# A change to a kernel

A Trainium2 kernel in Tile for eight cores. Each change is traced through the code before it is run; then its result is given, and at the end why.

## The inputs

From the reference program:

~~~python
D_MODEL = 1024
BATCH = 1
SEQ = 2048
DEPTH = 2
GRID_W = 64
CTX_LEN = 256
N_MIXERS = 2
N_A = (DEPTH + 1) // 2
N_B = DEPTH // 2
N_HEADS = 8
NOPE_DIM = 128
ROPE_DIM = 64
V_DIM = 128
Q_LORA = 384
KV_LORA = 256
ATTN_W = N_HEADS * V_DIM
MLA_IN = Q_LORA + KV_LORA + ROPE_DIM + ATTN_W
ROPE_BASE = 10000.0
Q_BLOCK = 128
CONV_W = D_MODEL
CONV_K = 31
CONV_PAD = CONV_K // 2
EPS = 1e-6
kernel_name = "hybrid_mla_conformer_prefix_dit"
_drawn_inputs = setup_float32
def setup_float32(seed: int = 0) -> dict:
    key = jax.random.key(0)
    ks = iter(jax.random.split(key, 32))
    f32 = jnp.float32
    def nrm(shape, scale):
        return jax.random.normal(next(ks), shape, f32) * scale
    d = D_MODEL
    return {
        "x": nrm((BATCH, SEQ, d), 1.0),
        "c": nrm((BATCH, d), 1.0),
        "ctx": nrm((BATCH, CTX_LEN, d), 1.0),
        "c_ctx": nrm((d,), 1.0),
        "w_mod": nrm((DEPTH, d, 3 * d), 0.3 * d ** -0.5),
        "b_mod": nrm((DEPTH, 3 * d), 0.01),
        "g_pre": 1.0 + nrm((DEPTH, d), 0.02),
        "g_post": 1.0 + nrm((DEPTH, d), 0.02),
        "mla_w_in": nrm((N_A, d, MLA_IN), d ** -0.5),
        "mla_g_q": 1.0 + nrm((N_A, Q_LORA), 0.02),
        "mla_w_uq": nrm((N_A, Q_LORA, N_HEADS * (NOPE_DIM + ROPE_DIM)), Q_LORA ** -0.5),
        "mla_g_kv": 1.0 + nrm((N_A, KV_LORA), 0.02),
        "mla_w_ukv": nrm((N_A, KV_LORA, N_HEADS * (NOPE_DIM + V_DIM)), KV_LORA ** -0.5),
        "mla_w_o": nrm((N_A, ATTN_W, d), ATTN_W ** -0.5),
        "cv_w_in": nrm((N_B, d, 3 * CONV_W), d ** -0.5),
        "cv_w_dw": nrm((N_B, CONV_K, 1, CONV_W), CONV_K ** -0.5),
        "cv_b_dw": nrm((N_B, CONV_W), 0.01),
        "cv_g_ln": 1.0 + nrm((N_B, CONV_W), 0.02),
        "cv_b_ln": nrm((N_B, CONV_W), 0.01),
        "cv_w_o": nrm((N_B, CONV_W, d), CONV_W ** -0.5),
    }
def setup_float32(seed=0):
    import zlib
    import numpy as np
    out = dict(_drawn_inputs(seed))
    spreads = {}
    factors = {'ctx': 5.01,
     'c_ctx': 3.106,
     'b_mod': 3.262,
     'g_pre': 8.0,
     'g_post': 8.0,
     'mla_g_q': 8.0,
     'mla_g_kv': 8.0,
     'cv_b_dw': 46.778,
     'cv_g_ln': 35.909,
     'cv_b_ln': 64.0}
    for name, (base, spread) in spreads.items():
        noise = np.random.default_rng([zlib.crc32(name.encode()), seed]).standard_normal(out[name].shape)
        drawn = base * np.exp(spread * noise) if base else spread * noise
        out[name] = __import__('jax').numpy.asarray(drawn.astype(out[name].dtype))
    for name, factor in factors.items():
        out[name] = (out[name] * factor).astype(out[name].dtype)
    return out
def setup_inputs():
    return {k: jnp.asarray(v).astype(jnp.bfloat16) for k, v in setup_float32(0).items()}
~~~

## The kernel

This version passes the check below. Parts that the changes do not touch are left out, as marked.

~~~python
import math
import numpy as np
import concourse.bass as bass
from concourse import mybir
from concourse.libnrt import PhysicalAddress
from concourse.replica_groups import get_dma_mask_from_physical, logical_to_physical_core_id
ACT = mybir.ActivationFunctionType
ALU = mybir.AluOpType
AX = mybir.AxisListType
BF = mybir.dt.bfloat16
F16 = mybir.dt.float16
F32 = mybir.dt.float32
CORES = ("core_a", "core_b", "hbm")
GROUPS = [list(range(8))]
EPS = 1e-6
NT = 320
def input_shard_spec():
    return {
        "ctx": (None, CORES, None),
        "w_mod": (None, None, CORES),
        "b_mod": (None, CORES),
        "mla_w_uq": (None, None, CORES),
        "mla_w_ukv": (None, None, CORES),
    }
def phys_of(logical, node):
    return PhysicalAddress.from_phys(logical_to_physical_core_id(logical, node), node_id=node)
def _rope_tables():
    half = 32
    freqs = (1.0 / (10000.0 ** (np.arange(0, half, 2, dtype=np.float32) / half))).astype(np.float32)
    t = np.arange(2048)
    rows = (t // 64).astype(np.float32)
    cols = (t % 64).astype(np.float32)
    ar = rows[None, :] * freqs[:, None]
    ac = cols[None, :] * freqs[:, None]
    cos = np.concatenate([np.cos(ar), np.cos(ar), np.cos(ac), np.cos(ac)], 0)
    sin = np.concatenate([-np.sin(ar), np.sin(ar), -np.sin(ac), np.sin(ac)], 0)
    return np.concatenate([cos, sin], 0).astype(np.float16)
def kernel(tc, ins, outs):
# ... lines 39 to 56 left out
    u_dram = nc.dram_tensor("u_scratch", [1024, 288], F16, kind="Internal")
    wd_dram = nc.dram_tensor("wd_scratch", [1024, 32], BF, kind="Internal")
    pool_cm = tc.sbuf_pool(name="sb", bufs=1)
    psum_cm = tc.psum_pool(name="ps", bufs=1)
    with pool_cm as sb, psum_cm as ps:
        cur = [0]
        def alloc(shape, dt, name, at=None):
            n = mybir.dt.size(dt)
            for s in shape[1:]:
                n *= s
            n = (n + 31) // 32 * 32
            if at is None:
                off = cur[0]
                cur[0] += n
            else:
                off = at[0]
                at[0] += n
            return sb.tile(shape, dt, name=name, offset=off)
        banks = [ps.tile([128, 512], F32, name=f"bank{i}") for i in range(8)]
# ... lines 76 to 88 left out
        twos = alloc([128, 1], BF, "twos")
        gg1bc = alloc([128, 1024], F16, "gg1bc")
        xT = alloc([128, 8, NT], BF, "xT")
        sg = alloc([128, 8, 288], F16, "sg")
# ... lines 93 to 98 left out
        ot = alloc([128, 8, 288], F16, "ot")
        small = alloc([128, 64], F32, "small")
        wst = alloc([128, 32], F32, "wst")
        mhalf = alloc([128, 1], F32, "mhalf")
# ... lines 103 to 142 left out
        on = [alloc([128, 128], F16, f"on{i}", r2b) for i in range(2)]
# ... lines 144 to 162 left out
        dgr = alloc([128, 2, 3, 128], F16, "dgr", r2c)
        x1tok = alloc([128, 2, 1024], F16, "x1tok", r2c)
        usb = alloc([128, 8, 288], F16, "usb", r2c)
        usig = alloc([128, 2, 288], F16, "usig", r2c)
        ush = alloc([128, 8, 4, 264], F16, "ush", r2c)
        gs = [alloc([128, 8, 128], F16, f"gs{b}", r2c) for b in range(2)]
        cT = [alloc([128, 8, 128], F16, f"cT{b}", r2c) for b in range(2)]
        csq = [alloc([128, 8, 128], BF, f"csq{b}", r2c) for b in range(2)]
        mu16 = [alloc([128, 128], F16, f"mu{b}", r2c) for b in range(2)]
        rl = [alloc([128, 128], F16, f"rl{b}", r2c) for b in range(2)]
        lst = [alloc([128, 8], F32, f"lst{b}", r2c) for b in range(2)]
        dgl = [alloc([128, 2, 128], F16, f"dgl{b}", r2c) for b in range(2)]
        z = [alloc([128, 8, 128], F16, f"z{b}", r2c) for b in range(2)]
        dg = alloc([128, 8, 128], F16, "dg", r2c)
        yf = alloc([128, 2, 1024], F32, "yf", [r2_start])
        pieces = [(t, 256 * i, 256) for t in range(2) for i in range(4)]
        outsb = [alloc([128, n], BF, f"outsb{q}", r2c) for q, (t, c0, n) in enumerate(pieces)]
        r2d = [cur[0]]
        every = [alloc([128, 8, n], BF, f"every{q}", r2d) for q, (t, c0, n) in enumerate(pieces)]
        E_ = mybir.EngineType
        order_cm = tc.manual_schedule(engines={E_.PE, E_.DVE, E_.Activation, E_.SP, E_.Pool})
        with order_cm:
# ... lines 185 to 195 left out
            nc.scalar.preload_act_table_set("silu_and_others")
            nc.gpsimd.dma_start(out=vrow[0:8, :], in_=ins["g_pre"][0].rearrange("(k n) -> k n", n=128))
            nc.gpsimd.dma_start(out=bmt[:], in_=ins["b_mod"][:, :].unsqueeze(0))
            for i, ap in enumerate([ins["g_pre"][1], ins["g_post"][0], ins["cv_b_dw"][0], ins["cv_g_ln"][0], ins["cv_b_ln"][0]]):
                nc.gpsimd.dma_start(out=vrow[8 * i + 8:8 * i + 16, :], in_=ap.rearrange("(k n) -> k n", n=128))
            nc.gpsimd.dma_start(out=vrow[48:51, :], in_=ins["mla_g_q"][0].rearrange("(k n) -> k n", n=128))
            nc.gpsimd.dma_start(out=vrow[51:53, :], in_=ins["mla_g_kv"][0].rearrange("(k n) -> k n", n=128))
            nc.gpsimd.dma_start(out=vrow[53:61, :], in_=ins["g_post"][1].rearrange("(k n) -> k n", n=128))
            nc.vector.memset(ones[:], 1.0)
            nc.vector.memset(twos[:], 2.0)
            nc.vector.memset(eps[:], EPS)
            nc.gpsimd.memset(mhalf[:], -0.5)
            nc.vector.memset(small[:, 0:3], 1024.0)
            nc.vector.memset(v[:, :, 128:129], 1.0)
            nc.vector.memset(wdT[:], 0.0)
# ... lines 211 to 216 left out
            def modulation(l, wm, ns):
                for i in range(3):
                    o = mps[:, i * 2:i * 2 + ns]
                    for k in range(8):
                        nc.tensor.matmul(o, lhsT=wm[:, k, 128 * i:128 * i + 128], rhs=csil[:, k, 0:ns], start=k == 0, stop=False)
                    nc.tensor.matmul(o, lhsT=bmt[0:1, l, 128 * i:128 * i + 128], rhs=ones[0:1, 0:ns], start=False, stop=True)
            def gather(dst, src, pattern):
                with tc.collective(replica_groups=GROUPS, shared_outs=[dst], sems=1) as cc:
                    (recv,) = cc.sems
                    inc = cc.remote_dma_broadcast_einops(dst, src, remote_sem=recv, repeat=pattern)
                    cc.wait_inc(recv, inc, acquire=[dst])
            def rstd(out, src, tmp, n):
                nc.scalar.activation(tmp, src, ACT.Ln, bias=eps[0:tmp.shape[0], :], scale=1.0 / n)
                nc.scalar.activation(out, tmp, ACT.Exp, scale=-0.5)
# ... lines 231 to 234 left out
            for k in (0, 4):
                nc.gpsimd.memset(win[0:1, k, 0:1], 0.0)
            nc.sync.dma_start(out=win[:, 0:4, :], in_=w[:, 0:4, 0:704])
            nc.sync.dma_start(out=win[:, 4:8, :], in_=w[:, 4:8, 0:704])
# ... lines 239 to 243 left out
            nc.sync.dma_start(out=tq[:], in_=tq_d[:, :])
            nc.scalar.activation(xn[:, 0, :].bitcast(BF), xin[:, 0, :], ACT.Square, accum_out=small[:, 0:1])
            nc.vector.tensor_tensor_reduce(xn[:, 1, 0:512].bitcast(BF), xin[:, 1, 0:512], xin[:, 1, 0:512], 1.0, 0.0, ALU.mult, ALU.add, small[:, 3:4])
            nc.scalar.activation(xn[:, 1, 512:1024].bitcast(BF), xin[:, 1, 512:1024], ACT.Square, accum_out=small[:, 1:2])
            nc.vector.tensor_tensor_reduce(lsq[0:64].rearrange("p a n -> p (a n)")[:, 0:1024], xin[0:64, 2, :], xin[0:64, 2, :], 1.0, 0.0, ALU.mult, ALU.add, small[0:64, 2:3])
            nc.gpsimd.tensor_tensor(small[:, 1:2], small[:, 1:2], small[:, 3:4], op=ALU.add)
            rstd(small[:, 8:10], small[:, 0:2], small[:, 4:6], 1024)
            rstd(small[0:64, 10:11], small[0:64, 2:3], small[0:64, 6:7], 1024)
            xdg = xn[:, 2, 0:384].rearrange("p (t n) -> p t n", n=128)
            for t in range(2):
                nc.vector.tensor_scalar(xdg[:, t, :], ident[:], small[:, 8 + t:9 + t], None, op0=ALU.mult)
            nc.vector.tensor_scalar(xdg[0:64, 2, 0:64], ident[0:64, 0:64], small[0:64, 10:11], None, op0=ALU.mult)
            vps = banks[6][:].bitcast(BF)
            nc.tensor.transpose(vps[:, 0:8], vrow[0:8, :], identb[0:8, 0:8])
# ... lines 258 to 263 left out
            a_x, a_c, gg0, a1 = (coef[:, 8 * i:8 * i + 8] for i in range(4))
            nc.vector.scalar_tensor_tensor(a_x, m0[:, 8:16, 0], 1.0, G_PRE0, op0=ALU.add, op1=ALU.mult)
            nc.vector.scalar_tensor_tensor(a_c, m0[:, 8:16, 1], 1.0, G_PRE0, op0=ALU.add, op1=ALU.mult)
            side = banks[4][:].rearrange("p (k n) -> p k n", n=64)
            kvps = [banks[6][:, 0:288], banks[5][:, 0:288]]
            def kv_mm(k):
                for j in range(2):
                    nc.tensor.matmul(kvps[j], lhsT=win[:, k, 384 + 128 * j:512 + 128 * j], rhs=h[:, k, 32:320], start=k == 0, stop=k == 7)
            def x_cols(k):
                bk = banks[k % 4]
                ks = slice(128 * k, 128 * k + 128)
                for t in range(2):
                    nc.tensor.matmul(bk[:, 128 * t:128 * t + 128], lhsT=xin[:, t, ks], rhs=xdg[:, t, :], start=True, stop=True)
                if k in (0, 2, 7):
                    nc.vector.tensor_scalar(h[:, k, 32:288], bk[:, 0:256], a_x[:, k:k + 1], m0[:, k, 0:1], op0=ALU.mult, op1=ALU.add)
                else:
                    nc.scalar.activation(h[:, k, 32:288], bk[:, 0:256], ACT.Identity, bias=m0[:, k, 0:1], scale=a_x[:, k:k + 1])
# ... lines 281 to 285 left out
            nc.vector.tensor_tensor(h[:, :, 288:320], side[:, :, 32:64], a_c.unsqueeze(2).to_broadcast([128, 8, 32]), op=ALU.mult)
            nc.vector.tensor_tensor(h[:, :, 288:320], h[:, :, 288:320], m0[:, 0:8, 1].unsqueeze(2).to_broadcast([128, 8, 32]), op=ALU.add)
            for k in range(4, 8):
                x_cols(k)
            for k in range(4):
                kv_mm(k)
            nc.vector.tensor_tensor(h[:, :, 0:32], side[:, :, 0:32], a_x.unsqueeze(2).to_broadcast([128, 8, 32]), op=ALU.mult)
            nc.vector.tensor_tensor(h[:, :, 0:32], h[:, :, 0:32], m0[:, 0:8, 0].unsqueeze(2).to_broadcast([128, 8, 32]), op=ALU.add)
            def rotate(eng, wt, s0, d0):
                src = wt[:, :, s0:s0 + 64].rearrange("p k (a b i) -> p k a b i", a=2, b=2)
                dst = wt[:, :, d0:d0 + 64].rearrange("p k (a b i) -> p k a b i", a=2, b=2)
                return src, dst
# ... lines 298 to 305 left out
            def cq_mm(j, k):
                nc.tensor.matmul(cqps[j], lhsT=win[:, k, 128 * j:128 * j + 128], rhs=h[:, k, 32:288], start=k == 0, stop=k == 7)
# ... lines 308 to 335 left out
            def gate_mm(m):
                gp = banks[4 + m % 4][:, 0:288]
                for k in range(8):
                    nc.tensor.matmul(gp, lhsT=wing[:, k, 128 * m:128 * m + 128], rhs=h[:, k, 0:288], start=k == 0, stop=k == 7)
                return gp
            def gate_act(m):
                nc.scalar.activation(sg[:, m, :], banks[4 + m % 4][:, 0:288], ACT.Silu)
# ... lines 343 to 354 left out
            for ap in [wm1[0:1, 0, 0:1], wing[0:1, 0, 512:513]]:
                nc.gpsimd.memset(ap, 0.0)
            for b in range(2):
                nc.vector.tensor_copy(dst[:, :, :, b, :], src[:, :, :, 1 - b, :])
# ... lines 359 to 368 left out
            SC = 1.0 / math.sqrt(192.0)
            kv_f = kvall[:].rearrange("p c r f -> p c (r f)")
            cq_f = cqall[:].rearrange("p c r f -> p c (r f)")
            kchunks = [(0, 512), (512, 512), (1024, 512), (1536, 512), (2048, 256)]
            for i, (c0, n) in enumerate(kchunks):
                bk = banks[i % 4][:, 0:n]
                for c in range(2):
                    nc.tensor.matmul(bk, lhsT=ukv[:, c, 0:128], rhs=kv_f[:, c, c0:c0 + n], start=c == 0, stop=c == 1)
                nc.scalar.copy(kn[:, c0:c0 + n], bk)
            def queries(i, bks):
                c0 = 512 * i
                for c in range(3):
                    nc.tensor.matmul(bks[0][:], lhsT=uq[:, c, 0:128], rhs=cq_f[:, c, c0:c0 + 512], start=c == 0, stop=c == 2)
                nc.scalar.activation(qn[:, c0:c0 + 512], bks[0][:], ACT.Copy, scale=SC)
                for c in range(3):
                    nc.tensor.matmul(bks[1][:], lhsT=uq[:, c, 128:256], rhs=cq_f[:, c, c0:c0 + 512], start=c == 0, stop=c == 2)
                nc.vector.tensor_tensor(qr[:, c0:c0 + 512], bks[1][:], tq[:, c0:c0 + 512], op=ALU.mult)
            for i in range(5):
                bk = banks[4 + i % 4]
# ... lines 388 to 402 left out
            def chunk(i, j, use):
                c0, n = kchunks[j]
                bk = banks[ring[0] % 7]
                ring[0] += 1
                use.append(bk)
                qs = slice(128 * i, 128 * i + 128)
                nc.tensor.matmul(bk[:, 0:n], lhsT=qn[:, qs], rhs=kn[:, c0:c0 + n], start=True, stop=False)
                nc.tensor.matmul(bk[:, 0:n], lhsT=qr[:, qs], rhs=kr[:, c0:c0 + n], start=False, stop=True)
                nc.vector.reduce_max(mx[i % 4][:, j:j + 1], bk[:, 0:n], axis=AX.X)
            def values(i, c_lo, c_hi):
                pt = ptr[i % 3]
                for c in range(c_lo, c_hi):
                    nc.tensor.matmul(obank[:, 0:129], lhsT=pt[:, c, :], rhs=v[:, c, :], start=c == 0, stop=c == 17)
                if c_hi == 18:
                    m = mx[i % 4]
                    m = mx[i % 4]
                    nc.vector.reciprocal(m[:, 6:7], obank[:, 128:129])
                    nc.vector.tensor_scalar(on[i % 2][:], obank[:, 0:128], m[:, 6:7], None, op0=ALU.mult)
            def turn(t, otp=otp):
                nc.tensor.transpose(otp, on[t % 2][:], ident[:])
                r, o = t // 2, 32 + 128 * (t % 2)
                nc.scalar.copy(osend[:, r, o:o + 128], otp)
                if t % 2 == 1 and r < 7:
                    nc.gpsimd.tensor_copy(osend[:, r + 1, 0:16], osend[:, r, 272:288])
                if t % 2 == 0 and r > 0:
                    nc.gpsimd.tensor_copy(osend[:, r - 1, 16:32], osend[:, r, 32:48])
            def head(i):
                use = []
# ... lines 431 to 444 left out
            def softmax(i, use):
                p = pt_[i % 2]
                for (c0, n), bk in zip(kchunks, use):
                    nc.scalar.activation(p[:, c0:c0 + n], bk[:, 0:n], ACT.Exp, bias=mx[i % 4][:, 5:6])
                if i < 15:
                    nc.sync.dma_start_transpose(out=ptr[i % 3][:], in_=p[:])
                    nc.sync.dma_start(out=cwin[:, i // 2, 1024 * (i % 2):1024 * (i % 2) + 1024], in_=cw[:, i // 2, 1024 * (i % 2):1024 * (i % 2) + 1024])
                    if i % 2 == 1:
                        nc.sync.dma_start(out=wo[:, i // 2, :], in_=wow[:, i // 2, :])
            def ring_pair():
                ring[0] += 2
                return [banks[(ring[0] - 2) % 7], banks[(ring[0] - 1) % 7]]
            def side_work():
                modulation(1, wm1, 1)
                nc.vector.tensor_copy(msend1[:, 0:3], mps[:, 0:6].rearrange("p (i s) -> p i s", s=2)[:, :, 0])
                nc.vector.memset(msend1[:, 3:4], 0.0)
                wps = obank[:].bitcast(BF)
                for m in range(8):
                    nc.tensor.transpose(wps[:, m * 32:m * 32 + 31], wd[0:31, 128 * m:128 * m + 128], identb[0:31, 0:31])
                nc.vector.tensor_copy(wdT[:, :, 0:31], wps[:, 0:256].rearrange("p (m t) -> p m t", t=32)[:, :, 0:31])
                nc.gpsimd.dma_start(out=wd_dram[:, :].rearrange("(m p) t -> p m t", p=128), in_=wdT[:])
                for s in range(4):
                    for g in range(4):
                        nc.gpsimd.dma_start(out=wv[32 * s:32 * s + 32, :, g, :], in_=wd_dram[:, 8 * s:8 * s + 8].rearrange("(m g c) j -> g c m j", g=4, c=32)[g])
                nc.gpsimd.tensor_tensor(
                    wc[:],
                    i32m[:].unsqueeze(1).to_broadcast([128, 256, 32]),
                    wv[:].rearrange("p m g j -> p (m g j)").unsqueeze(2).to_broadcast([128, 256, 32]),
                    op=ALU.mult,
                )
            for i in range(16):
                use = head(i)
                if i < 3:
                    queries(i + 1, ring_pair())
                if i == 1:
                    side_work()
                softmax(i, use)
            nc.sync.dma_start(out=cwin[:, 7, 1024:2048], in_=cw[:, 7, 1024:2048])
            nc.sync.dma_start(out=wo[:, 7, :], in_=wow[:, 7, :])
            nc.sync.dma_start(out=xin2[:, 0:2, :], in_=xd[bass.ds(pid * 256, 256), :].rearrange("(t p) n -> p t n", p=128))
            nc.sync.dma_start(out=xin2[0:16, 2, :], in_=xd[bass.ds((pid * 256 + 2032) % 2048, 16), :])
            nc.sync.dma_start(out=xin2[16:32, 2, :], in_=xd[bass.ds((pid * 256 + 256) % 2048, 16), :])
            def flip(j):
                c0, n = kchunks[j]
                bk = banks[ring[0] % 7][:].bitcast(F16)
                ring[0] += 1
                for c in range(n // 128):
                    nc.tensor.transpose(bk[:, 128 * c:128 * c + 128], pt_[1][:, c0 + 128 * c:c0 + 128 * c + 128], ident[:])
                nc.vector.tensor_copy(ptr[15 % 3][:, c0 // 128:(c0 + n) // 128, :], bk[:, 0:n].rearrange("p (c q) -> p c q", q=128))
            def gate_late(m):
                gp = banks[ring[0] % 7][:, 0:288]
                ring[0] += 1
                for k in range(8):
                    nc.tensor.matmul(gp, lhsT=wing[:, k, 128 * m:128 * m + 128], rhs=h[:, k, 0:288], start=k == 0, stop=k == 7)
                nc.scalar.activation(sg[:, m, :], gp, ACT.Silu)
            def values_late(t, bk):
                for c in range(18):
                    nc.tensor.matmul(bk[:, 0:129], lhsT=ptr[t % 3][:, c, :], rhs=v[:, c, :], start=c == 0, stop=c == 17)
                m = mx[t % 4]
                nc.vector.reciprocal(m[:, 6:7], bk[:, 128:129])
                nc.vector.tensor_scalar(on[t % 2][:], bk[:, 0:128], m[:, 6:7], None, op0=ALU.mult)
            gate_late(4)
            values(13, 0, 18)
            flip(0)
            flip(1)
            turn(13)
            flip(2)
            flip(3)
            flip(4)
            late = ring_pair()
            values_late(15, late[0])
            values_late(14, late[1])
            turn(15)
            turn(14, late[0][:].bitcast(F16)[:, 512:640])
            gate_late(5)
            gate_late(6)
            for t in range(3):
                np_ = 128 if t < 2 else 32
                xb = banks[ring[0] % 7][:].bitcast(BF)
                ring[0] += 1
                for k in range(8):
                    nc.tensor.transpose(xb[:, k * np_:(k + 1) * np_], xin2[0:np_, t, 128 * k:128 * k + 128], identb[0:np_, 0:np_])
                pv = xb[:, 0:8 * np_].rearrange("p (k n) -> p k n", k=8)
                if t < 2:
                    nc.vector.tensor_copy(xT[:, :, 32 + 128 * t:160 + 128 * t], pv)
                else:
                    nc.vector.tensor_copy(xT[:, :, 0:32], pv)
            gate_late(7)
            nc.scalar.preload_act_table_set("natural_log_exp_and_others")
            with tc.collective(replica_groups=GROUPS, shared_outs=[ot[:], mall1[:]], sems=2) as cc:
                ra, rb = cc.sems
                ia = cc.remote_dma_broadcast_einops(ot[:], osend[:], remote_sem=ra, rearrange="R p S f -> S p R f")
                ib = cc.remote_dma_broadcast_einops(mall1[:], msend1[:], remote_sem=rb, repeat="R p f -> S p R f")
                cc.wait_inc(ra, ia, acquire=[ot[:]])
                cc.wait_inc(rb, ib, acquire=[mall1[:]])
            nc.gpsimd.memset(cwing[0:1, 0, 0:1], 0.0)
            nc.gpsimd.memset(cwo[0:1, 0, 0:1], 0.0)
            nc.sync.dma_start(out=cwing[:], in_=cw[:, :, 2048:3072])
            nc.sync.dma_start(out=cwo[:], in_=ins["cv_w_o"][0].rearrange("(k p) n -> p k n", p=128))
            for k in range(8):
                nc.vector.tensor_tensor(og[:, k, :], ot[:, k, :], sg[:, k, :], op=ALU.mult)
            TOK = [(32, 128), (160, 128), (0, 32)]
            def power(out, src):
                nc.gpsimd.tensor_tensor(out, src, mhalf[:].to_broadcast(list(src.shape)), op=ALU.pow)
            def y_mm(ms, k):
                for m in ms:
                    nc.tensor.matmul(banks[m % 4][:, 0:288], lhsT=wo[:, k, 128 * m:128 * m + 128], rhs=og[:, k, :], start=k == 0, stop=k == 7)
            def y_sq(m):
                nc.scalar.activation(yg2[:, m % 4, :], yg[:, m, :], ACT.Square)
            def y_out(m):
                yp = banks[m % 4][:, 0:288]
                nc.scalar.activation(ysq[:, m % 4, :], yp, ACT.Square, scale=1.0 / 32)
                nc.vector.tensor_scalar(yg[:, m, :], yp, gg0[:, m:m + 1], None, op0=ALU.mult)
                if m >= 1:
                    y_sq(m - 1)
                nc.vector.tensor_tensor(xy[:, m % 4, :], yg[:, m, :], xT[:, m, 0:288], op=ALU.mult)
            def y_sum_sq(m):
                for i, (c, n) in enumerate(TOK):
                    nc.tensor.matmul(banks[5][:, i:i + 1], lhsT=ysq[:, m % 4, c:c + 128], rhs=ones[:, 0:1], start=m == 0 and i == 0, stop=m == 7 and i == 2)
            def y_sum(m):
                for i, (c, n) in enumerate(TOK):
                    nc.tensor.matmul(banks[6][:, i:i + 1], lhsT=yg2[:, m % 4, c:c + 128], rhs=ones[:, 0:1], start=m == 0 and i == 0, stop=False)
                for i, (c, n) in enumerate(TOK):
                    nc.tensor.matmul(banks[6][:, 3 + i:4 + i], lhsT=xy[:, m % 4, c:c + 128], rhs=twos[:], start=False, stop=m == 7 and i == 2)
            def diag(col, slot, i):
                n = TOK[i][1]
                nc.vector.tensor_scalar(dgr[:, slot, i, 0:n], ident[:, 0:n], wst[:, col + i:col + i + 1], None, op0=ALU.mult)
            def spread(slot, bank, dst):
                for i, (c, n) in enumerate(TOK):
                    nc.tensor.matmul(bank[:, c:c + n], lhsT=ones[:], rhs=dgr[:, slot, i, 0:n], start=True, stop=True)
                nc.scalar.copy(dst[:], bank[:, 0:288])
            m1 = mall1[:, :, 0:3]
            m1c = coef[:, 40:64]
            nc.vector.tensor_copy(m1c.rearrange("p (r i) -> p r i", i=3), m1)
            nc.vector.scalar_tensor_tensor(a1, m1c[:, 8:16], 1.0, G_PRE1, op0=ALU.add, op1=ALU.mult)
            nc.vector.tensor_tensor(m1c[:, 16:24], m1c[:, 16:24], G_POST1, op=ALU.mult)
            for k in range(8):
                nc.gpsimd.tensor_scalar(dg[:, k, :], ident[:], m1c[:, 16 + k:17 + k], None, op0=ALU.mult)
            for k in range(8):
                y_mm((0, 1, 2), k)
            for m in range(3):
                y_out(m)
            for k in range(8):
                y_mm((3,), k)
            y_out(3)
            y_sum_sq(0)
            y_sum(0)
            for m in range(4, 8):
                for k in range(8):
                    y_mm((m,), k)
                if m < 7:
                    y_out(m)
                    y_sum_sq(m - 3)
                    y_sum(m - 3)
                if m == 5:
                    for k in range(8):
                        nc.tensor.matmul(banks[(4, 7)[k // 4]][:, 128 * (k % 4):128 * (k % 4) + 128], lhsT=ones[:], rhs=dg[:, k, :], start=True, stop=True)
                    for i in range(2):
                        nc.scalar.copy(gg1bc[:, 512 * i:512 * i + 512], banks[(4, 7)[i]][:])
            r3 = wst[:, 3:6]
            yp = banks[7 % 4][:, 0:288]
            nc.scalar.activation(ysq[:, 7 % 4, :], yp, ACT.Square, scale=1.0 / 32)
            for m in range(4, 8):
                y_sum_sq(m)
            nc.vector.tensor_scalar(yg[:, 7, :], yp, gg0[:, 7:8], None, op0=ALU.mult)
            y_sq(6)
            nc.vector.tensor_tensor(xy[:, 7 % 4, :], yg[:, 7, :], xT[:, 7, 0:288], op=ALU.mult)
            rstd(r3, banks[5][:, 0:3], wst[:, 0:3], 1)
            y_sq(7)
            for m in range(4, 8):
                y_sum(m)
            def yr_step(k):
                nc.vector.tensor_tensor(yg[:, k:k + 2, :], yg[:, k:k + 2, :], rsy[:].unsqueeze(1).to_broadcast([128, 2, 288]), op=ALU.mult)
            def x1_step(k):
                nc.vector.tensor_tensor(x1[:, k:k + 2, :], yg[:, k:k + 2, :], xT[:, k:k + 2, 0:288], op=ALU.add)
            def og_step(k):
                nc.vector.tensor_tensor(og[:, k, :], x1[:, k, :], rs1[:], op=ALU.mult)
            nc.vector.tensor_copy(wst[:, 24:30], banks[6][:, 0:6])
            for i in range(3):
                nc.vector.scalar_tensor_tensor(wst[:, 6 + i:7 + i], wst[:, 24 + i:25 + i], wst[:, 3 + i:4 + i], wst[:, 27 + i:28 + i], op0=ALU.mult, op1=ALU.add)
            diag(3, 0, 0)
            for i in range(3):
                nc.vector.scalar_tensor_tensor(wst[:, 9 + i:10 + i], wst[:, 6 + i:7 + i], wst[:, 3 + i:4 + i], small[:, i:i + 1], op0=ALU.mult, op1=ALU.add)
            diag(3, 0, 1)
            nc.vector.tensor_scalar(wst[:, 12:15], wst[:, 9:12], 0.0, None, op0=ALU.max)
            diag(3, 0, 2)
            rstd(wst[:, 21:24], wst[:, 12:15], wst[:, 15:18], 1024)
            spread(0, banks[7], rsy)
            for i in range(3):
                diag(21, 1, i)
            spread(1, banks[5], rs1)
            yr_step(0)
            x1_step(0)
            nc.gpsimd.tensor_tensor(yg[:, 6:8, :], yg[:, 6:8, :], rsy[:].unsqueeze(1).to_broadcast([128, 2, 288]), op=ALU.mult)
            nc.gpsimd.tensor_tensor(x1[:, 6:8, :], yg[:, 6:8, :], xT[:, 6:8, 0:288], op=ALU.add)
            def h1_step(k):
                if k in (0, 2):
                    nc.vector.tensor_scalar(h1[:, k, :], og[:, k, :], a1[:, k:k + 1], m1c[:, k:k + 1], op0=ALU.mult, op1=ALU.add)
                else:
                    nc.scalar.activation(h1[:, k, :], og[:, k, :], ACT.Identity, bias=m1c[:, k:k + 1], scale=a1[:, k:k + 1])
            yr_step(2)
            og_step(0)
            og_step(1)
            h1_step(0)
            h1_step(1)
            x1_step(2)
            og_step(2)
            og_step(3)
            h1_step(2)
            h1_step(3)
            yr_step(4)
            x1_step(4)
            for k in range(4, 8):
                og_step(k)
                h1_step(k)
            nc.scalar.preload_act_table_set("silu_and_others")
            def ba_mm(m, k):
                nc.tensor.matmul(banks[2 * (m % 2)][:, 0:288], lhsT=cwin[:, k, 1024 + 128 * m:1152 + 128 * m], rhs=h1[:, k, :], start=k == 0, stop=k == 7)
                nc.tensor.matmul(banks[2 * (m % 2) + 1][:, 0:288], lhsT=cwin[:, k, 128 * m:128 * m + 128], rhs=h1[:, k, :], start=k == 0, stop=k == 7)
            def ba_out(m):
                b1 = banks[2 * (m % 2)][:, 0:288]
                b0 = banks[2 * (m % 2) + 1][:, 0:288]
                th = usig[:, m % 2, :]
                nc.scalar.activation(th, b1, ACT.Tanh, scale=0.5)
                nc.vector.scalar_tensor_tensor(usb[:, m, 16:272], th[:, 32:288], 1.0, b0[:, 32:288], op0=ALU.add, op1=ALU.mult)
                nc.vector.scalar_tensor_tensor(usb[:, m, 0:16], th[:, 0:16], 1.0, b0[:, 0:16], op0=ALU.add, op1=ALU.mult)
                nc.vector.scalar_tensor_tensor(usb[:, m, 272:288], th[:, 16:32], 1.0, b0[:, 16:32], op0=ALU.add, op1=ALU.mult)
                ends = usb[:, m, :].rearrange("p (a b) -> p a b", b=16)[:, 0:18:17, :]
                nc.vector.tensor_tensor(ends, ends, maskt[:].rearrange("p (a b) -> p a b", b=16), op=ALU.mult)
                dr = u_dram[128 * m:128 * m + 128, :]
                nc.gpsimd.dma_start(out=dr, in_=usb[:, m, :])
                for s in range(4):
                    nc.sync.dma_start(out=ush[32 * s:32 * s + 32, m, :, 0:263], in_=dr.rearrange("(g c) n -> c g n", c=32)[:, :, 8 * s + 1:8 * s + 264])
            cring = [0]
            def conv(m, b):
                cp = banks[4 + cring[0] % 2][:, 0:128]
                cring[0] += 1
                for j in range(8):
                    for g in range(4):
                        nc.tensor.matmul(cp[32 * g:32 * g + 32, :], lhsT=wc[:, (m * 4 + g) * 8 + j, :], rhs=ush[:, m, g, j + 128 * b:j + 128 * b + 128], start=j == 0, stop=j == 7, tile_position=(0, 32 * g))
                nc.scalar.activation(cT[b][:, m, :], cp, ACT.Identity, bias=B_DW[:, m:m + 1])
            def conv_sq(m, b):
                nc.vector.tensor_tensor(csq[b][:, m, :], cT[b][:, m, :], cT[b][:, m, :], op=ALU.mult)
            def ln_sum(m, b):
                nc.tensor.matmul(banks[6 + b][:, 0:1], lhsT=cT[b][:, m, :], rhs=ones[:, 0:1], start=m == 0, stop=False)
                nc.tensor.matmul(banks[6 + b][:, 1:2], lhsT=csq[b][:, m, :], rhs=ones[:, 0:1], start=False, stop=m == 7)
            def g_mm(ms, b, bank):
                for m in ms:
                    for k in range(8):
                        nc.tensor.matmul(bank[:, 128 * (m % 4):128 * (m % 4) + 128], lhsT=cwing[:, k, 128 * m:128 * m + 128], rhs=h1[:, k, 32 + 128 * b:160 + 128 * b], start=k == 0, stop=k == 7)
            def g_out(q, b, bank):
                nc.scalar.activation(gs[b][:, 4 * q:4 * q + 4, :], bank[:].rearrange("p (m n) -> p m n", m=4), ACT.Silu)
            def ln_stats(b):
                st = lst[b]
                nc.vector.tensor_scalar(st[:, 0:2], banks[6 + b][:, 0:2], 1.0 / 1024, None, op0=ALU.mult)
                nc.vector.tensor_scalar(dgl[b][:, 0, :], ident[:], st[:, 0:1], None, op0=ALU.mult)
                nc.vector.scalar_tensor_tensor(st[:, 2:3], st[:, 0:1], st[:, 0:1], st[:, 1:2], op0=ALU.mult, op1=ALU.subtract)
                nc.vector.tensor_scalar(st[:, 3:4], st[:, 2:3], -1.0, 0.0, op0=ALU.mult, op1=ALU.max)
                nc.vector.tensor_scalar(st[:, 5:6], st[:, 3:4], EPS, None, op0=ALU.add)
                nc.gpsimd.tensor_tensor(st[:, 4:5], st[:, 5:6], mhalf[:], op=ALU.pow)
            def ln_diag(b):
                nc.vector.tensor_scalar(dgl[b][:, 1, :], ident[:], lst[b][:, 4:5], None, op0=ALU.mult)
            def ln_spread(b, i):
                o = banks[6 + b][:, 128 + 128 * i:256 + 128 * i]
                nc.tensor.matmul(o, lhsT=ones[:], rhs=dgl[b][:, i, :], start=True, stop=True)
                nc.scalar.copy((mu16, rl)[i][b][:], o)
            def ln_center(b):
                for q in range(2):
                    nc.vector.tensor_tensor(cT[b][:, 4 * q:4 * q + 4, :], cT[b][:, 4 * q:4 * q + 4, :], mu16[b][:].unsqueeze(1).to_broadcast([128, 4, 128]), op=ALU.subtract)
            def ln_scale(m, b):
                nc.vector.tensor_tensor(cT[b][:, m, :], cT[b][:, m, :], rl[b][:], op=ALU.mult)
                nc.scalar.activation(z[b][:, m, :], cT[b][:, m, :], ACT.Silu, bias=B_LN[:, m:m + 1], scale=G_LN[:, m:m + 1])
            def z_gate(m, b):
                nc.vector.tensor_tensor(z[b][:, m, :], z[b][:, m, :], gs[b][:, m, :], op=ALU.mult)
            def out_mm(b, k, i):
                nc.tensor.matmul(banks[2 * b + i][:], lhsT=z[b][:, k, :], rhs=cwo[:, k, 512 * i:512 * i + 512], start=k == 0, stop=k == 7)
            for k in range(8):
                ba_mm(0, k)
                ba_mm(1, k)
            ba_out(0)
            ba_out(1)
            def rows(t):
                tp = banks[7][:].bitcast(F16)
                for k in range(8):
                    nc.tensor.transpose(tp[:, 128 * k:128 * k + 128], x1[:, k, 32 + 128 * t:160 + 128 * t], ident[:])
                nc.vector.tensor_copy(x1tok[:, t, :], tp)
            for m in range(2, 8):
                for k in range(8):
                    ba_mm(m, k)
                ba_out(m)
                if m < 4:
                    rows(m - 2)
                if m >= 3:
                    conv(m - 3, 0)
                if m >= 4:
                    conv_sq(m - 4, 0)
            g_mm(range(0, 4), 0, banks[0])
            g_out(0, 0, banks[0])
            conv(5, 0)
            conv_sq(4, 0)
            g_mm(range(4, 8), 0, banks[1])
            g_out(1, 0, banks[1])
            conv(6, 0)
            conv_sq(5, 0)
            for m in range(5):
                ln_sum(m, 0)
            conv(7, 0)
            conv_sq(6, 0)
            conv_sq(7, 0)
            ln_sum(5, 0)
            conv(0, 1)
            ln_sum(6, 0)
            ln_sum(7, 0)
            ln_stats(0)
            conv(1, 1)
            ln_spread(0, 0)
            ln_diag(0)
            ln_center(0)
            conv(2, 1)
            conv(3, 1)
            conv_sq(0, 1)
            conv_sq(1, 1)
            ln_spread(0, 1)
            ln_scale(0, 0)
            ln_scale(1, 0)
            z_gate(0, 0)
            for m in range(4, 8):
                conv(m, 1)
                g_mm(range(m - 4, m - 3), 1, banks[2])
                ln_scale(m - 2, 0)
                z_gate(m - 3, 0)
                conv_sq(m - 2, 1)
            conv_sq(6, 1)
            for m in range(7):
                ln_sum(m, 1)
            conv_sq(7, 1)
            P2P = mybir.EngineType.Pool
            outr = outs[0][0].rearrange("(r t p) f -> p r t f", p=128, t=2)
            with tc.collective(replica_groups=GROUPS, shared_outs=[e[:] for e in every], sems=len(pieces)) as cc:
                def tail_stats(b):
                    st = small[:, 16 + 8 * b:24 + 8 * b]
                    for i in range(2):
                        junk = ysq[:].rearrange("p a n -> p (a n)")[:, 512 * i:512 * i + 512]
                        nc.scalar.activation(junk, banks[2 * b + i][:], ACT.Square, scale=1.0 / 32, accum_out=st[:, i:i + 1])
                def tail_gate(b, i):
                    sl = slice(512 * i, 512 * i + 512)
                    nc.vector.tensor_tensor(yf[:, b, sl], banks[2 * b + i][:], gg1bc[:, sl], op=ALU.mult)
                def tail_rstd(b):
                    st = small[:, 16 + 8 * b:24 + 8 * b]
                    nc.vector.scalar_tensor_tensor(st[:, 2:3], st[:, 0:1], st[:, 1:2], eps[:], op0=ALU.add, op1=ALU.add)
                    power(st[:, 3:4], st[:, 2:3])
                def tail_out(q):
                    t, c0, n = pieces[q]
                    nc.vector.scalar_tensor_tensor(outsb[q][:], yf[:, t, c0:c0 + n], small[:, 19 + 8 * t:20 + 8 * t], x1tok[:, t, c0:c0 + n], op0=ALU.mult, op1=ALU.add)
                def send(qs):
                    for arm in tc.SwitchCoreId([P2P], n=128):
                        rank = arm.logical % 8
                        root = phys_of(arm.logical - rank, arm.node_id_4)
                        for q in qs:
                            cc.remote_dma(
                                every[q][:, rank, :],
                                outsb[q][:],
                                remote_sem=cc.sems[q],
                                pid=root.pnc,
                                routing_id=root.rid,
                                dma_engine_mask=get_dma_mask_from_physical(arm.pa.phys, root.phys),
                            )
                def receive(b):
                    for q, (t, c0, n) in enumerate(pieces):
                        if t == b:
                            for arm in tc.SwitchCoreId([P2P], n=128):
                                rank = arm.logical % 8
                                root = phys_of(arm.logical - rank, arm.node_id_4)
                                if rank == 0:
                                    total = 0
                                    for r in range(8):
                                        total += bin(get_dma_mask_from_physical(phys_of(arm.logical + r, arm.node_id_4).phys, root.phys)).count("1")
                                    cc.wait_inc(cc.sems[q], total, acquire=[every[q][:]])
                            with tc.If(pid == 0):
                                nc.sync.dma_start(out=outr[:, :, t, c0:c0 + n], in_=every[q][:])
                def outs_mm(b, ks):
                    for k in ks:
                        for i in range(2):
                            out_mm(b, k, i)
                outs_mm(0, (0,))
                ln_sum(7, 1)
                ln_stats(1)
                for m in range(6, 8):
                    ln_scale(m, 0)
                    z_gate(m - 1, 0)
                z_gate(7, 0)
                g_out(0, 1, banks[2])
                outs_mm(0, (1, 2))
                ln_spread(1, 0)
                ln_diag(1)
                ln_center(1)
                outs_mm(0, (3, 4, 5))
                ln_spread(1, 1)
                outs_mm(0, (6, 7))
                g_mm(range(4, 8), 1, banks[4])
                ln_scale(0, 1)
                ln_scale(1, 1)
                z_gate(0, 1)
                tail_stats(0)
                tail_gate(0, 0)
                tail_gate(0, 1)
                tail_rstd(0)
                ln_scale(2, 1)
                z_gate(1, 1)
                ln_scale(3, 1)
                z_gate(2, 1)
                tail_out(0)
                tail_out(1)
                send([0, 1])
                g_out(1, 1, banks[4])
                ln_scale(4, 1)
                z_gate(3, 1)
                tail_out(2)
                tail_out(3)
                send([2, 3])
                for m in range(5, 8):
                    ln_scale(m, 1)
                    z_gate(m - 1, 1)
                z_gate(7, 1)
                receive(0)
                for k in range(6):
                    for i in range(2):
                        out_mm(1, k, i)
                for i in range(2):
                    for k in range(6, 8):
                        out_mm(1, k, i)
                tail_stats(1)
                tail_gate(1, 0)
                tail_rstd(1)
                tail_gate(1, 1)
                for q in range(4, 8):
                    tail_out(q)
                send(range(4, 8))
                receive(1)
~~~

## The check

Each version is built for the chip and then run in the instruction-level simulator with its race detector on. The run must end, and the outputs must be finite and agree with the reference within bounds. A version can fail by a data race, a semaphore race, a deadlock, NaN or inf, wrong values, a read of memory that it has not written, or a refusal by the build. The simulator fills memory that was never written with NaN and refuses most reads of bytes that still belong to an earlier tile. Tile gives a tile its slot at its first write; tiles of one tag take their slots in the order in which the code first writes them, while other ready work may be reordered; a deadlock over slots is found when the kernel is built. The race detector takes semaphore waits and drains, with what follows from them, as order. Queue order serves between TensorE's matmuls and transposes, except in the row-tile case below; on another engine it does not order a compute instruction's write after an earlier compute instruction's read, whatever the distance. It also counts as data races, when nothing orders them, two engines on one PSUM bank and 32-partition quadrant, reads included; two matmuls from different row tiles of one tiling mode into one bank and quadrant; and two Pool instructions in which different Q7 cores both read or both write the same 16 partitions, the cores being counted from each operand's start partition. A wait on an engine's compute instruction covers its earlier compute instructions. Most reads of SBUF or PSUM bytes last written under another tensor's name are refused, padding included.

## Change 1, to the kernel above

~~~diff
--- before.py
+++ after.py
@@ -642,11 +642,11 @@
                     nc.vector.tensor_scalar(h1[:, k, :], og[:, k, :], a1[:, k:k + 1], m1c[:, k:k + 1], op0=ALU.mult, op1=ALU.add)
                 else:
                     nc.scalar.activation(h1[:, k, :], og[:, k, :], ACT.Identity, bias=m1c[:, k:k + 1], scale=a1[:, k:k + 1])
-            yr_step(2)
             og_step(0)
             og_step(1)
             h1_step(0)
             h1_step(1)
+            yr_step(2)
             x1_step(2)
             og_step(2)
             og_step(3)
@@ -711,8 +711,12 @@
             def ln_center(b):
                 for q in range(2):
                     nc.vector.tensor_tensor(cT[b][:, 4 * q:4 * q + 4, :], cT[b][:, 4 * q:4 * q + 4, :], mu16[b][:].unsqueeze(1).to_broadcast([128, 4, 128]), op=ALU.subtract)
+            def ln_mul(m, b):
+                nc.vector.tensor_tensor(cT[b][:, m, :], cT[b][:, m, :], rl[b][:], op=ALU.mult)
             def ln_scale(m, b):
-                nc.vector.tensor_tensor(cT[b][:, m, :], cT[b][:, m, :], rl[b][:], op=ALU.mult)
+                ln_mul(m, b)
+                ln_act(m, b)
+            def ln_act(m, b):
                 nc.scalar.activation(z[b][:, m, :], cT[b][:, m, :], ACT.Silu, bias=B_LN[:, m:m + 1], scale=G_LN[:, m:m + 1])
             def z_gate(m, b):
                 nc.vector.tensor_tensor(z[b][:, m, :], z[b][:, m, :], gs[b][:, m, :], op=ALU.mult)
@@ -793,9 +797,9 @@
                     st = small[:, 16 + 8 * b:24 + 8 * b]
                     nc.vector.scalar_tensor_tensor(st[:, 2:3], st[:, 0:1], st[:, 1:2], eps[:], op0=ALU.add, op1=ALU.add)
                     power(st[:, 3:4], st[:, 2:3])
-                def tail_out(q):
+                def tail_out(q, eng=nc.vector):
                     t, c0, n = pieces[q]
-                    nc.vector.scalar_tensor_tensor(outsb[q][:], yf[:, t, c0:c0 + n], small[:, 19 + 8 * t:20 + 8 * t], x1tok[:, t, c0:c0 + n], op0=ALU.mult, op1=ALU.add)
+                    eng.scalar_tensor_tensor(outsb[q][:], yf[:, t, c0:c0 + n], small[:, 19 + 8 * t:20 + 8 * t], x1tok[:, t, c0:c0 + n], op0=ALU.mult, op1=ALU.add)
                 def send(qs):
                     for arm in tc.SwitchCoreId([P2P], n=128):
                         rank = arm.logical % 8
@@ -842,30 +846,34 @@
                 ln_spread(1, 1)
                 outs_mm(0, (6, 7))
                 g_mm(range(4, 8), 1, banks[4])
-                ln_scale(0, 1)
-                ln_scale(1, 1)
-                z_gate(0, 1)
+                for m in range(4):
+                    ln_mul(m, 1)
                 tail_stats(0)
+                for m in range(4):
+                    ln_act(m, 1)
                 tail_gate(0, 0)
                 tail_gate(0, 1)
                 tail_rstd(0)
-                ln_scale(2, 1)
+                z_gate(0, 1)
+                ln_mul(4, 1)
                 z_gate(1, 1)
-                ln_scale(3, 1)
+                ln_mul(5, 1)
                 z_gate(2, 1)
                 tail_out(0)
-                tail_out(1)
+                tail_out(1, nc.gpsimd)
                 send([0, 1])
                 g_out(1, 1, banks[4])
-                ln_scale(4, 1)
+                ln_act(4, 1)
+                ln_act(5, 1)
                 z_gate(3, 1)
+                ln_scale(6, 1)
+                z_gate(4, 1)
                 tail_out(2)
-                tail_out(3)
+                tail_out(3, nc.gpsimd)
                 send([2, 3])
+                ln_scale(7, 1)
                 for m in range(5, 8):
-                    ln_scale(m, 1)
-                    z_gate(m - 1, 1)
-                z_gate(7, 1)
+                    z_gate(m, 1)
                 receive(0)
                 for k in range(6):
                     for i in range(2):
~~~

### Trace

1. Hunks in order.
 - x1 section: `yr_step(2)` moves below `h1_step(1)`. Touches yg[:, 2:4] and rsy on DVE.
 - `ln_scale` is split into `ln_mul` (DVE, cT and rl) and `ln_act` (ACT, cT to z).
 - `tail_out` gains an `eng` argument with default `nc.vector`.
 - Tail sequence: `ln_mul`, `ln_act` and `z_gate` for b=1 are reordered around `tail_stats(0)`, `tail_gate(0, *)` and `tail_rstd(0)`. `tail_out(1)` and `tail_out(3)` go to `nc.gpsimd`. Touches cT[1], z[1], gs[1], outsb[1], outsb[3] and small; banks 0, 1 and 4 are read nearby.

2. Does any moved step of the x1 section read yg before its scaling? The order becomes yr_step(0), x1_step(0), the two Pool operations on 6:8, og_step(0), og_step(1), h1_step(0), h1_step(1), yr_step(2), x1_step(2). x1_step(0) wrote x1[:, 0:2], all that og_step(0) and og_step(1) read beside rs1. yr_step(2) writes yg[:, 2:4] directly before `x1[:, k:k + 2, :], yg[:, k:k + 2, :]` reads it with k=2. Each yg pair is still multiplied once: 0, 2 and 4 on DVE, 6 on Pool.

3. Could og or h1 lie over yg or rsy, so that the later yr_step(2) finds its input overwritten? Their offsets are left out. The printed order answers it: in the old code x1_step(2) already read yg[:, 2:4] after og_step(0..1) and h1_step(0..1), and yr_step(4) read rsy later still. Those bytes therefore had to survive these four steps already, under the same names. The move asks for no longer lifetime.

4. The names. `ln_scale` calls `ln_act`, whose `def` stands below it. Python resolves it at the call, and the first call, `ln_scale(0, 0)`, comes after all the definitions. For b=0 the instructions are the same pair in the same order.

5. Every index of b=1, by hand. ln_mul: 0, 1, 2, 3 in the first loop, then 4, 5, then 6 and 7 through ln_scale. Each cT[1] slice is multiplied by rl[1] once. ln_act: 0 to 3 in the loop after tail_stats(0), then 4 and 5 after `g_out(1, 1, banks[4])`, then 6 and 7. z_gate: 0, 1, 2, 3, 4, then `range(5, 8)`. Each runs once, with its ln_act earlier: z_gate(3) after the loop, z_gate(4) after ln_act(4), z_gate(7) after ln_scale(7, 1). No index is missed or doubled.

6. Is the gate ready? `g_out(0, 1, banks[2])` writes gs[1][:, 0:4] before outs_mm(0, (1, 2)), so z_gate(0..3) find it. gs[1][:, 4:8] comes from `g_out(1, 1, banks[4])`; the first reader is z_gate(4, 1), now inside the send gap but after that g_out. rl[1] comes from ln_spread(1, 1), and the subtraction from ln_center(1), both before the first ln_mul(0, 1). Tile orders these pairs with semaphores.

7. In-place hazard: ln_mul(m, 1) overwrites cT[1][m], read earlier by the ln_sum matmuls and conv_sq. ln_center(1) already overwrites all of cT[1] before it and carries that ordering. ACT later reads cT[1][m] for ln_act, and no later DVE write touches the slice. z_gate writes z[1] in place after ACT wrote it. out_mm(1, k, i) is issued after receive(0), when all eight gates have been issued.

8. PSUM. tail_stats(0) reads banks 0 and 1 on ACT; tail_gate(0, 0) and tail_gate(0, 1) read the same banks on DVE. The Trainium skill's PSUM page makes two reading engines on one bank a collision. Program order remains tail_stats then tail_gate, on one tensor per bank, and Tile serializes a same-bank pair of engines within a tensor. The new ln_act between them touches only SBUF. Bank 4 is filled by g_mm and read once, by g_out(1, 1). Banks 2 and 3 take out_mm(1, ...) after g_out(0, 1) has read bank 2. No new overlap appears.

9. The Pool `scalar_tensor_tensor`. Operands for q=1: outsb[1] BF [128, 256], yf[:, 0, 256:512] F32, scalar small[:, 19:20] F32, x1tok[:, 0, 256:512] F16. All are in SBUF, so GpSimd's bar on PSUM does not apply; tail_gate has already moved the PSUM data into yf. Both stream inputs start at partition 0. q=3 uses columns 768:1024. The Trainium skill does not say whether this opcode has a Pool form; multiply and add are ordinary elementwise arithmetic, and the kernel already runs tensor_tensor with mixed inputs and tensor_scalar with a pointer scalar on Pool. A refusal remains a small risk.

10. Is the Pool read of small[:, 19:20] ordered after the Pool `power(st[:, 3:4], st[:, 2:3])`? st starts at 16, so st[:, 3:4] is column 19, written on all 128 partitions. Completion of consecutive Pool instructions is not a barrier between Q7 cores, by the skill's GPSIMD page. Here core k reads only partitions that core k wrote, and Tile records the read-after-write and emits its wait. DVE's tail_out(0) reads the same column beside it; between these two instructions, read with read is no hazard in SBUF.

11. Does send see outsb[1]? `outsb[q][:]` is the source of cc.remote_dma in a Pool arm, and the writer is now Pool too. Issue order would not cover a DMA read, so a wait on completion is needed. The tracked access to outsb[1] gives one, as it does for osend, which Pool's tensor_copy and ACT write before the collective sends it. outsb[0] still waits on DVE. outsb[q] are separate tensors of 512 bytes per partition, so DVE and Pool write disjoint bytes.

12. Deadlock? Each engine's queue follows one sequential program in which every consumer stands after its producer. Pool: power, tail_out(1), send [0, 1], tail_out(3), send [2, 3], receive(0). tail_out(3) needs yf, column 19 and x1tok, all produced without anything from receive. A receive on the root waits only for the eight cores' sends, which precede their own receives. Semaphore totals per piece are unchanged: one remote_dma per piece and rank.

13. Values: the arithmetic, order of operations and dtypes are the same; only engine and position change. ysq as junk and columns 16 and 17 as accumulators have the same writers, and Square and Silu keep the table loaded for the section.

14. Weighing: no fault follows from the printed lines. The riskiest new access is send's DMA reading outsb[1] just written by Pool; Tile's tracking of that tile, on `outsb[q][:]` as output and as source, closes it. The remaining doubt is a builder limit on the Pool opcode. The forecast is a pass.

Verdict before the run: it passes the check (chance of passing: 83 in 100).

### Result

The version was refused by the build.

~~~text
ValueError: I-2742: Engine Pool is invalid for TensorScalarPtr instruction. Must be DVE. A scalar_tensor_tensor runs only on the Vector engine (DVE), and the compiler refuses the program. Use nc.vector.scalar_tensor_tensor
~~~

## Why change 1 failed

Another version passed the same check. Against the failing version:

~~~diff
--- before.py
+++ after.py
@@ -790,16 +790,16 @@
                     for i in range(2):
                         junk = ysq[:].rearrange("p a n -> p (a n)")[:, 512 * i:512 * i + 512]
                         nc.scalar.activation(junk, banks[2 * b + i][:], ACT.Square, scale=1.0 / 32, accum_out=st[:, i:i + 1])
-                def tail_gate(b, i):
+                def tail_gate(b, i, eng=nc.vector):
                     sl = slice(512 * i, 512 * i + 512)
-                    nc.vector.tensor_tensor(yf[:, b, sl], banks[2 * b + i][:], gg1bc[:, sl], op=ALU.mult)
+                    eng.tensor_tensor(yf[:, b, sl], banks[2 * b + i][:], gg1bc[:, sl], op=ALU.mult)
                 def tail_rstd(b):
                     st = small[:, 16 + 8 * b:24 + 8 * b]
                     nc.vector.scalar_tensor_tensor(st[:, 2:3], st[:, 0:1], st[:, 1:2], eps[:], op0=ALU.add, op1=ALU.add)
                     power(st[:, 3:4], st[:, 2:3])
-                def tail_out(q, eng=nc.vector):
+                def tail_out(q):
                     t, c0, n = pieces[q]
-                    eng.scalar_tensor_tensor(outsb[q][:], yf[:, t, c0:c0 + n], small[:, 19 + 8 * t:20 + 8 * t], x1tok[:, t, c0:c0 + n], op0=ALU.mult, op1=ALU.add)
+                    nc.vector.scalar_tensor_tensor(outsb[q][:], yf[:, t, c0:c0 + n], small[:, 19 + 8 * t:20 + 8 * t], x1tok[:, t, c0:c0 + n], op0=ALU.mult, op1=ALU.add)
                 def send(qs):
                     for arm in tc.SwitchCoreId([P2P], n=128):
                         rank = arm.logical % 8
@@ -860,7 +860,7 @@
                 ln_mul(5, 1)
                 z_gate(2, 1)
                 tail_out(0)
-                tail_out(1, nc.gpsimd)
+                tail_out(1)
                 send([0, 1])
                 g_out(1, 1, banks[4])
                 ln_act(4, 1)
@@ -869,7 +869,7 @@
                 ln_scale(6, 1)
                 z_gate(4, 1)
                 tail_out(2)
-                tail_out(3, nc.gpsimd)
+                tail_out(3)
                 send([2, 3])
                 ln_scale(7, 1)
                 for m in range(5, 8):
~~~

The change gives `tail_out` a parameter `eng=nc.vector` and makes its body `eng.scalar_tensor_tensor(outsb[q][:], yf[:, t, c0:c0 + n], ...)`. Two calls pass Pool: `tail_out(1, nc.gpsimd)` and `tail_out(3, nc.gpsimd)`. Each asks for a scalar_tensor_tensor on the Pool engine, which the message calls a TensorScalarPtr instruction.

The rule comes from the message: "Engine Pool is invalid for TensorScalarPtr instruction. Must be DVE", and a scalar_tensor_tensor "runs only on the Vector engine (DVE)". Shapes, dtypes, memory and ordering play no part. The message does not name the call; `tail_out(1, nc.gpsimd)`, the first of the two traced, is the likely one.

The repair restores `def tail_out(q):` with `nc.vector.scalar_tensor_tensor` and drops `nc.gpsimd` from both calls. That removes the illegal instruction, so it is a cure. The new `eng` parameter of `tail_gate` keeps its default at every printed call and changes nothing there. The reordering of `ln_mul`, `ln_act`, `z_gate` and `yr_step(2)` stays in the passing version.

On a chip. The build refuses this version, so no program exists and nothing reaches a chip.

The trace in hindsight. Step 9 visited the right line and weighed it wrongly. It wrote that "multiply and add are ordinary elementwise arithmetic" and that a refusal "remains a small risk". It did ask whether this opcode has a Pool form, but then inferred Pool's support for it from two others, `tensor_tensor` and `tensor_scalar`. Step 14 ranked the risks wrongly: it called the DMA read of `outsb[1]` the riskiest new access and left the opcode as a remaining doubt.

The printed kernel gave a hint, though no proof: every scalar_tensor_tensor in it is on `nc.vector`, including tiny ones such as the `st[:, 2:3]` line in `tail_rstd`, whose next operation, `power`, runs on Pool. The operations printed on `nc.gpsimd` are memset, tensor_copy, tensor_tensor, tensor_scalar and DMA starts. The VectorE page names it among Vector instructions.

Step 11 also counts ACT and Pool as writers of `osend`; that is right. Step 12 puts `receive(0)` in Pool's queue as a wait, which is wrong: `cc.wait_inc` by default executes nothing and holds no engine; the root's later read of `every[q]`, by `nc.sync.dma_start`, waits for the count. Its finding of no deadlock does not depend on this. The value checks and the other ordering checks settle nothing about whether the opcode may be built for Pool.

To carry over. When a change moves an instruction to another engine, check that this exact opcode exists there: a scalar_tensor_tensor is Vector-only, even though Pool accepts tensor_tensor and tensor_scalar on the same kind of SBUF operands.
